# A change to a kernel

A Trainium2 kernel in raw Bass. Each change is traced through the code before it is run; then its result is given, and at the end why.

## The inputs

From the reference program:

~~~python
D_MODEL = 1024
BATCH = 1
SEQ = 256
DEPTH = 2
PL_DIM = 256
N_EVEN = (DEPTH + 1) // 2
N_ODD = DEPTH // 2
CONV_A_WIDTH = D_MODEL
CONV_A_KERNEL = 3
GDN_HEADS = 8
GDN_HEAD_DIM = 128
GDN_WIDTH = GDN_HEADS * GDN_HEAD_DIM
GDN_CONV_KERNEL = 4
GDN_CHUNK = 64
HGRN_HEAD_DIM = 128
HGRN_WIDTH = 2 * D_MODEL
HGRN_HEADS = HGRN_WIDTH // HGRN_HEAD_DIM
HGRN_CHUNK = 32
EVEN_IN = 4 * CONV_A_WIDTH + 4 * GDN_WIDTH + 2 * GDN_HEADS
EVEN_MIX = CONV_A_WIDTH + GDN_WIDTH
ODD_IN = 4 * HGRN_WIDTH
ODD_MIX = HGRN_WIDTH
DEEPNORM_ALPHA = (2.0 * DEPTH) ** 0.25
DEEPNORM_BETA = (8.0 * DEPTH) ** -0.25
NORM_EPS = 1e-5
DEPTH_2 = 1
N_MIXERS = 3
RMS_EPS = 1e-6
BLOCK = 128
NEG = -1e30
SWA_HEAD_DIM = 64
SWA_HEADS = D_MODEL // SWA_HEAD_DIM
SWA_KV_HEADS = SWA_HEADS // 8
SWA_GROUP = SWA_HEADS // SWA_KV_HEADS
WINDOW = 128
SB_HEAD_DIM = 64
SB_HEADS = D_MODEL // SB_HEAD_DIM
RET_QK_DIM = 256
RET_HEADS = D_MODEL // RET_QK_DIM
RET_V_DIM = 2 * RET_QK_DIM
D_FF = 4 * D_MODEL
def setup_inputs(seed=0):
    out = dict(first_inputs(seed))
    for name, value in second_inputs(seed + 1).items():
        if name != "x":
            out[name + "_2"] = value
    return out
def setup_inputs(seed=0):
    import zlib
    import numpy as np
    out = dict(_drawn_inputs(seed))
    spreads = {}
    factors = {'gdn_norm_g': 8.0,
     'lower_bounds': 8.0,
     'hgrn_norm_g': 8.0,
     'attn_norm_2': 6.432,
     'mlp_norm_2': 9.416,
     'final_norm_2': 8.113,
     'swa_sinks_2': 8.0}
    for name, (base, spread) in spreads.items():
        noise = np.random.default_rng([zlib.crc32(name.encode()), seed]).standard_normal(out[name].shape)
        drawn = base * np.exp(spread * noise) if base else spread * noise
        out[name] = __import__('jax').numpy.asarray(drawn.astype(out[name].dtype))
    for name, factor in factors.items():
        out[name] = (out[name] * factor).astype(out[name].dtype)
    return out
~~~

## The kernel

This version passes the check below. Parts that the changes do not touch are left out, as marked.

~~~python
from contextlib import ExitStack
import concourse.bass as bass
from concourse import mybir
F32 = mybir.dt.float32
F32R = mybir.dt.float32r
I32 = mybir.dt.int32
ALU = mybir.AluOpType
ACT = mybir.ActivationFunctionType
AX_X = mybir.AxisListType.X
P = 128
T = 256
NT = T // P
D = 1024
KT = D // P
COLS = 512
RAWK = 4
SPLK = 2
NRAW = 6
NSPL = 6
AHEAD = 5
GH = 8
HH = 16
AH = 16
AD = 64
ALPHA = 4.0 ** 0.25
EPS = 1e-5
RMS_EPS = 1e-6
LEVELS = [1, 2, 4, 8, 16, 32, 64]
STACK_A = 96
CONV_A, LB, LNG, LNB, ATTN, MLPN, GDNG, HGRNG, STACK_B = 0, 24, 56, 72, 88, 96, 104, 105, 106
C_ID, C_UPTO, C_AFTER, C_ONES = 0, P, 2 * P, 3 * P
# ... lines 32 to 34 left out
C_DIST = C_PICK + len(LEVELS) * P // 2
# ... lines 36 to 39 left out
GD_PARTS = ("gd_k", "gd_q", "gd_v", "gd_z")
GD_COLUMNS = {"gd_q": 0, "gd_k": 1, "gd_v": 2, "gd_z": 3}
HG_PARTS = ("hg_f", "hg_q", "hg_v", "hg_z")
HG_COLUMNS = {"hg_q": 0, "hg_f": 1, "hg_v": 2, "hg_z": 3}
SKEW = 10
# ... lines 45 to 48 left out
def load_list():
    def chunks(name, first, n):
        return [(name, first + i, 0, half) for i in range(n) for half in range(2)]
    def out_projection(name):
        first = [(name, c, 0, half) for c in range(2) for half in range(2)]
# ... lines 54 to 63 left out
LOADS = load_list()
SPLITS = 2 * len(LOADS)
FIRST_SPLIT = {}
UNITS_DONE = {}
for _n, (_name, _i, _g, _half) in enumerate(LOADS):
    FIRST_SPLIT.setdefault((_name, _i, _g), 2 * _n)
# ... lines 70 to 74 left out
for _i in range(HH // 2):
    UNITS_DONE[("qf", _i)] = UNITS_DONE[("hg_q", _i)]
    UNITS_DONE[("vz", _i)] = UNITS_DONE[("hg_z", _i)]
GROUPS = [("x_t", 0), ("x_t", 1)] + [(name, p) for p in range(GH // 2) for name in ("gd_kq", "gd_vz")] + [("hcbz", j) for j in range(KT)]
GROUPS += [("out_even", 0), ("out_even", 1)]
# ... lines 80 to 86 stand in the diff
    PAIR[_g] = _last if _g[0] == "score" and _g[1] > 0 else 1 - _last
    BEFORE[_g] = _used[PAIR[_g]]
    _used[PAIR[_g]] += 1
    _last = PAIR[_g]
TURNED = {g: i + 1 for i, g in enumerate(g for g in GROUPS if g not in UNITS_DONE)}
# ... lines 92 to 94 left out
GDN_AT = {GDN_FIRST[half] + n: (half, s) for half in range(2) for s, n in enumerate(GDN_BEHIND)}
Q_SPREAD = 128.0
PE_STEPS = [(s, g) for s in range(GSTEPS) for g in range(2) if (s, g) not in ((17, 1), (18, 0))]
DVE_STEPS = PE_STEPS
def pe_step(half, s, g):
# ... lines 100 to 105 stand in the diff
def build(nc, a, consts, out):
    with ExitStack() as ctx:
        def sem(name):
            return ctx.enter_context(nc.semaphore(name))
        def sb(name, shape, dt=F32, stack=ctx):
            return stack.enter_context(nc.sbuf_tensor(name, shape, dt))
        raw = sb("raw", [P, NRAW, SPLK * COLS])
        whi = sb("whi", [P, NSPL, SPLK * COLS], F32R)
        wlo = sb("wlo", [P, NSPL, SPLK * COLS], F32R)
        con = sb("con", [P, C_ALL])
        colA = sb("colA", [P, STACK_A])
        colB = sb("colB", [P, STACK_B])
        lbc = sb("lbc", [P, 7, HH])
        xtok = sb("xtok", [P, NT, D])
        x_hi = sb("x_hi", [P, KT, T], F32R)
        x_lo = sb("x_lo", [P, KT, T], F32R)
        ya_hi = sb("ya_hi", [P, KT, T], F32R)
        ya_lo = sb("ya_lo", [P, KT, T], F32R)
        with ExitStack() as ph:
# ... lines 125 to 131 stand in the diff
        ident = con[:, C_ID:C_ID + P]
        upto = con[:, C_UPTO:C_UPTO + P]
        after = con[:, C_AFTER:C_AFTER + P]
        ones = con[:, C_ONES:C_ONES + P]
# ... lines 136 to 138 left out
        ndist = con[:, C_DIST:C_DIST + 3 * P]
# ... lines 140 to 174 left out
        zt = sb("zt", [P, NT, D])
        gb = sb("gb", [P, 2, D])
        eg = sb("eg", [P, 2, COLS])
        xf = sb("xf", [P, 2, 2 * T])
        ptk = sb("ptk", [P, NT, T])
        p_hi = sb("p_hi", [P, NT, T], F32R)
        p_lo = sb("p_lo", [P, NT, T], F32R)
        stats = sb("stats", [P, NT, 2, 6])
        mv = sb("mv", [P, NT, 4])
        root = sb("root", [P, T])
        with ExitStack() as ph:
# ... lines 186 to 196 stand in the diff
            hi, lo, b = ((ya_hi, ya_lo, 0), (yb_hi, yb_lo, 8))[c // 2] if c < 4 else (ac_hi, ac_lo, 16)
            return hi[:, 4 * c - b:4 * c - b + 4, :], lo[:, 4 * c - b:4 * c - b + 4, :]
        DB = [[ctx.enter_context(nc.psum_tensor(f"dense{i}{j}", [P, 512], F32)) for j in range(2)] for i in range(2)]
        SB = [ctx.enter_context(nc.psum_tensor(f"bank{i}", [P, 512], F32)) for i in range(4)]
# ... lines 201 to 204 left out
        split_used = sem("split_used")
# ... lines 206 to 212 left out
        sinks_loaded = sem("sinks_loaded")
# ... lines 214 to 232 left out
        x_ready = sem("x_ready")
# ... lines 234 to 261 left out
        r_done = sem("r_done")
# ... lines 263 to 298 left out
        hg_hi = sem("hg_hi")
        hg_ready = sem("hg_ready")
        att_in = sem("att_in")
        att_neg = sem("att_neg")
# ... lines 303 to 308 stand in the diff
        att_hi = sem("att_hi")
        att_ready = sem("att_ready")
        relu_done = sem("relu_done")
        a_hi_done = sem("a_hi_done")
        a_ready = sem("a_ready")
        final_done = sem("final_done")
        vec_chain, act_chain = sem("vec_chain"), sem("act_chain")
        def pair_of(name, i):
            return DB[PAIR[(name, i)]]
        def unit_slot(u):
            return raw[:, u % NRAW, :]
        def weights(c, part):
            name, i, g, half = c
            k0 = (g * KT + half * RAWK + part * SPLK) * P
            def rows(w, n=SPLK):
# ... lines 324 to 326 left out
            if name in GD_COLUMNS:
                first = (4 + GD_COLUMNS[name]) * D + i * 2 * P
                return wide(a["w_in_even"][0][:, first:first + 2 * P])
            if name == "hcbz":
                return rows(a["w_in_even"][0][:, 0:4 * D]).rearrange("p k (s c) -> p k s c", s=4)[:, :, :, i * P:(i + 1) * P]
            if name in HG_COLUMNS:
                first = HG_COLUMNS[name] * 2 * D + i * 2 * P
                return wide(a["w_in_odd"][0][:, first:first + 2 * P])
            if name == "pl":
                return a["w_pl"][i][part * P:(part + 1) * P, :].rearrange("(k p) c -> p k c", p=P)
            tensor, layer, col = {"out_even": ("w_out_even", 0, i), "out_odd": ("w_out_odd", 0, i), "gate": ("w_pl_gate", i // 2, i % 2),
                                  "q_att": ("swa_w_qkv_2", 0, i), "o_att": ("swa_w_o_2", 0, i),
                                  "up": ("mlp_w_up_2", 0, i), "down": ("mlp_w_down_2", 0, i)}[name]
            w = a[tensor][layer]
            return rows(w[:, col * COLS:(col + 1) * COLS])
        ready_at = []
        total = [0] * NRAW
# ... lines 344 to 349 stand in the diff
            def load_x(c):
                cols = slice(c * COLS, (c + 1) * COLS)
                for i in range(NT):
                    sp.dma_start(xtok[:, i, cols], a["x"][0, i * P:(i + 1) * P, cols]).then_inc(x_loaded[c], 16)
            load_x(0)
            for u in range(SPLITS):
                c, part, slot = LOADS[u // 2], u % 2, u % NRAW
                if u == 1:
                    load_x(1)
                if u == NRAW:
                    for row, name in ((CONV_A, "conv_a_w"), (LB, "lower_bounds"), (LNG, "ln_g"), (LNB, "ln_b"), (ATTN, "attn_norm_2"),
                                      (MLPN, "mlp_norm_2"), (GDNG, "gdn_norm_g"), (HGRNG, "hgrn_norm_g")):
# ... lines 362 to 376 left out
                elif c[0] == "hcbz":
                    d, w = dst.rearrange("p (k s c) -> p k s c", k=SPLK, s=4), weights(c, part)
                    for k in range(SPLK):
                        sp.dma_start(d[:, k], w[:, k]).then_inc(raw_ready[slot], 16)
                else:
                    w = weights(c, part)
                    sp.dma_start(dst.rearrange("p (k c) -> p k c", k=w.shape[1]), w).then_inc(raw_ready[slot], 16)
            for i in range(NT):
                sp.wait_ge(final_done, 2 * i + 1)
                sp.dma_start(out[0, i * P:(i + 1) * P, 0:COLS], zt[:, i, 0:COLS]).then_inc(stored, 16)
        @block.gpsimd
# ... lines 388 to 397 stand in the diff
                    pool.wait_ge(split_used, u - NSPL + 1)
                slot, half = u % NSPL, SPLK * COLS // 2
                first = half if u < FIRST_SPLIT[("up", 0, 0)] else 0
                if first:
                    pool.tensor_tensor(wlo[:, slot, 0:half], unit_slot(u)[:, 0:half], whi[:, slot, 0:half].bitcast(F32), ALU.subtract)
                pool.tensor_tensor(wlo[:, slot, first:2 * half], unit_slot(u)[:, first:2 * half], whi[:, slot, first:2 * half].bitcast(F32),
                                   ALU.subtract).then_inc(lo_done, 1)
                beside = u - FIRST_SPLIT[("q_att", 1, 0)] - AHEAD
# ... lines 406 to 411 left out
        def _(pe):
            at = {"unit": 0}
# ... lines 414 to 440 left out
            def token_unit(name, i, q, xh, xl, start, stop):
                wh, wl = unit_ready()
                bank = pair_of(name, i)
                for kk in range(SPLK):
                    k = q * SPLK + kk
                    for t in range(NT):
                        tok = slice(t * P, (t + 1) * P)
# ... lines 448 to 450 left out
            def dense_feature(name, i, q, xh, xl):
                feature_unit(name, i, q, xh, xl).then_inc(split_used, 1)
            def transposes(name, first, src, source_ready, counts, halves=range(2)):
                for c in halves:
                    pe.wait_ge(source_ready, counts[c])
                    group_start(name, first + c)
                    bank = pair_of(name, first + c)
                    for b in range(2):
                        for j in range(2):
                            for t in range(NT):
                                k = 4 * c + 2 * b + j
                                last = pe.transpose(bank[b][:, j * T + t * P:j * T + (t + 1) * P], src[:, t, k * P:(k + 1) * P], ident)
                    last.then_inc(turned, 1)
            def token_half(u, bank, t, q, xh, xl, start, stop):
                wh, wl = unit_ready(u)
                tok = slice(t * P, (t + 1) * P)
                for kk in range(SPLK):
                    k = q * SPLK + kk
                    last = three(bank[:, :], (xh[:, k, tok], xl[:, k, tok]), (wh[:, kk, :], wl[:, kk, :]),
                                 start=start and kk == 0, stop=stop and kk == SPLK - 1)
                return last
# ... lines 472 to 484 left out
            def layer_tail(layer):
                first = at["unit"] - SKEW
# ... lines 487 to 502 left out
                for k in range(2):
                    wh, wl = unit_ready(first + 16 + k)
                    for t in range(NT):
                        tok = slice(t * P, (t + 1) * P)
# ... lines 507 to 564 left out
            def gd_dense(n):
                p, part, half = n // 8, GD_PARTS[n // 2 % 4], n % 2
# ... lines 567 to 584 left out
            def unit(g_buf, u):
# ... lines 586 to 588 left out
            def gdn(half, s):
                for g in range(2):
# ... lines 591 to 593 left out
                    tok = slice(g * P, (g + 1) * P)
# ... lines 595 to 698 left out
            def hg_dense(g):
                p, part, half = g // 8, HG_PARTS[g // 2 % 4], g % 2
# ... lines 701 to 708 left out
                if g == 1:
                    last.then_inc(split_used, 2)
                elif g != 2:
                    last.then_inc(split_used, 1)
            def hg_levels(p, k):
                par, s = p % 2, LEVELS[k - 1]
# ... lines 715 to 737 left out
            def hg_out(p):
                par = p % 2
# ... lines 740 to 784 left out
            for q in range(4):
                wh, wl = unit_ready()
                for kk in range(SPLK):
                    k = q * SPLK + kk
                    for t in range(2):
                        cols = slice(t * P, (t + 1) * P)
                        three(bank[0][:, t * T:(t + 1) * T], (wh[:, kk, cols], wl[:, kk, cols]), (x_hi[:, k, :], x_lo[:, k, :]),
                              start=(k == 0 and t == 0), stop=(k == KT - 1))
                        last = three(bank[1][:, t * P:(t + 1) * P], (x_hi[:, k, cols], x_lo[:, k, cols]),
                                     (wh[:, kk, 2 * P:3 * P], wl[:, kk, 2 * P:3 * P]), start=(k == 0 and t == 0), stop=(k == KT - 1))
                last.then_inc(split_used, 1)
            def o_unit(c, q):
                if q == 0:
# ... lines 798 to 803 stand in the diff
                    if t == 0:
                        pe.wait_ge(att_in, 4)
                    if t == 4:
                        pe.wait_ge(att_in, 6)
                    group_start("score", t)
                    bank = pair_of("score", t)
                    for j in range(2):
                        part = slice(j * AD, (j + 1) * AD)
                        pe.matmul(bank[j][:, 0:T], qa[part, t, P:T], ka[part, t // 4, :], start=True, stop=True)
                        last = pe.matmul(bank[j][:, T:T + P], qa[part, t, 0:P], ka[part, t // 4, 0:P], start=True, stop=True)
# ... lines 814 to 838 stand in the diff
                    for j in range(2):
                        part = slice(j * AD, (j + 1) * AD)
                        probs = pt[:, r % 2, :]
                        pe.matmul(SB[r % 2][part, 0:P], va[:, 0, v], probs[:, (4 + j) * P:(5 + j) * P], start=True, stop=True)
# ... lines 843 to 859 stand in the diff
            for g in range(4):
                for c in range(2):
                    if g == 0:
                        group_start("down", c)
                    for q in range(4):
# ... lines 865 to 868 left out
                        bank = pair_of("down", c)
                        for kk in range(SPLK):
                            for t in range(NT):
                                tok = slice(t * P, (t + 1) * P)
# ... lines 873 to 875 left out
                        last.then_inc(split_used, 1)
        @block.scalar
        def _(act):
            raised = {}
            at = {"unit": 0}
            def link(ins, sem_=act_chain):
                ins.then_inc(sem_, 1)
                settle(sem_)
            def settle(sem_):
                raised[id(sem_)] = raised.get(id(sem_), 0) + 1
                act.wait_ge(sem_, raised[id(sem_)])
# ... lines 887 to 890 left out
            def split_until(end):
                while at["unit"] < min(end, SPLITS):
                    u = at["unit"]
                    act.wait_ge(raw_ready[u % NRAW], ready_at[u])
                    if u >= NSPL:
                        act.wait_ge(split_used, u - NSPL + 1)
                        act.wait_ge(lo_done, u - NSPL + 1)
                    act.activation(whi[:, u % NSPL, :], unit_slot(u), ACT.Copy).then_inc(hi_done, 1)
                    at["unit"] += 1
            def group_ready(name, i):
                if (name, i) in UNITS_DONE:
                    act.wait_ge(split_used, UNITS_DONE[(name, i)])
                else:
                    act.wait_ge(turned, TURNED[(name, i)])
            def take_hi(src, hi, base, parts=range(4)):
                for b in parts:
                    act.wait_ge(xf_done, base + b + 1)
                    act.activation(hi[:, 2 * b:2 * b + 2, :], src[:, b % 2, :].rearrange("p (k t) -> p k t", k=2), ACT.Copy).then_inc(xhi_done, 1)
                    settle(xhi_done)
            def take_p(layer):
                act.wait_ge(p_t, layer + 1)
                act.activation(p_hi[:, :, :], SB[0][:, :].rearrange("p (k t) -> p k t", k=2), ACT.Copy).then_inc(p_hi_done, 1)
                settle(p_hi_done)
            def load_rows(layer):
                act.dma_start(ptk[:, :, :], a["p"][layer, 0].rearrange("(t p) c -> p t c", p=P)).then_inc(p_loaded, 16)
                act.dma_start(gb[:, 0, :], a["ln_g"][layer:layer + 1, :].broadcast_to([P, D])).then_inc(norm_rows, 16)
                act.dma_start(gb[:, 1, :], a["ln_b"][layer:layer + 1, :].broadcast_to([P, D])).then_inc(norm_rows, 16)
            def rstd(n, eps):
# ... lines 919 to 921 left out
                act.activation(mv[:, :, 2:3], mv[:, :, 2:3], ACT.Exp, scale=-0.5).then_inc(rstd_done, 1)
# ... lines 923 to 926 left out
            act.dma_start(gate_rows[:, 0, :], a["a_log"][0:1, :].broadcast_to([P, GH])).then_inc(rows_loaded, 16)
            act.dma_start(gate_rows[:, 1, :], a["dt_bias"][0:1, :].broadcast_to([P, GH])).then_inc(rows_loaded, 16)
# ... lines 929 to 934 left out
            act.activation(tail_hi[:, :, :], tail_w[:, :, :], ACT.Copy).then_inc(tail_split, 1)
            settle(tail_split)
            def gates():
                act.wait_ge(tail_turned, 1)
                act.activation(gt[:, 0:2, :, :].rearrange("p s t h -> p t s h"),
                    SB[1][:, T:T + 32].rearrange("p (t s h) -> p t s h", t=2, s=2), ACT.Copy).then_inc(tail_copied, 1)
# ... lines 941 to 944 left out
                act.activation(gate_rows[:, 0, :], gate_rows[:, 0, :], ACT.Exp).then_inc(gates_tanh, 1)
# ... lines 946 to 948 left out
                act.activation(gt[:, 4, :, :], gt[:, 4, :, :], ACT.Ln, bias=1.0).then_inc(gates_log, 1)
                settle(gates_log)
                tables(SILU_TABLES)
            PART = {"k": (0, GH, 0), "q": (1, 0, 1), "v": (2, 2 * GH, 0)}
            def conv_taps(p, part):
                si, col, b = PART[part]
# ... lines 955 to 986 left out
            def gdn(half, s):
                for g in range(2):
# ... lines 989 to 998 left out
                    if s == 18:
                        act.wait_ge(gdn_vector, dve_step(half, 17, 0))
                        hh = 4 * half + 2 * g
                        link(act.activation(B[:, :].rearrange("p (h t) -> p h t", h=2), qT[:, hh:hh + 2, :], ACT.Square,
                                            scale=(EPS * P * Q_SPREAD) ** 0.5))
# ... lines 1004 to 1113 left out
            def x2_high(layer, c, t):
                act.wait_ge(x2_turned, part_count(layer, c, t))
                bank, tok = pair_of(OUT[layer], c)[t], slice(t * P, (t + 1) * P)
# ... lines 1117 to 1124 left out
            def layer_end(layer):
                first = FIRST_SPLIT[(OUT[layer], 0, 0)]
# ... lines 1127 to 1152 left out
            def hg_forget(p):
# ... lines 1154 to 1158 left out
                for i in range(2):
                    h, cols = 2 * p + i, slice(i * T, (i + 1) * T)
                    act.activation(bank[:, cols], fth[:, cols], ACT.Identity, scale=lbc[:, 5, h:h + 1], bias=lbc[:, 4, h:h + 1]).then_inc(hg_decay, 1)
# ... lines 1162 to 1169 left out
            def hg_value(p):
# ... lines 1171 to 1173 left out
                act.activation(vtok[:, p % 2, :], pair_of("vz", p)[0][:, :], ACT.Copy).then_inc(hg_v, 1)
# ... lines 1175 to 1188 left out
            def hg_root(p):
# ... lines 1190 to 1192 left out
                act.activation(SB[3][:, :], SB[3][:, :], ACT.Exp, scale=-0.5).then_inc(hg_rs, 1)
                settle(hg_rs)
                tables(SILU_TABLES)
            def hg_high(p):
                act.wait_ge(hg_y, p + 1)
                hi = (ya_hi, yb_hi)[p // 4]
                act.activation(hi[:, 2 * (p % 4):2 * (p % 4) + 2, :], SB[3][:, :].rearrange("p (h t) -> p h t", h=2), ACT.Copy).then_inc(hg_hi, 1)
# ... lines 1200 to 1221 left out
            load_rows(1)
            layer_end(1)
            split_until(FIRST_SPLIT[("q_att", 0, 0)] + 1 + AHEAD)
            rstd(0, RMS_EPS)
# ... lines 1226 to 1258 stand in the diff
                bank = pair_of("up", c)
                for b in range(2):
                    act.wait_ge(relu_done, 2 * c + b + 1)
                    link(act.activation(bank[b][:, :], bank[b][:, :], ACT.Square))
                    act.activation(act_tiles(c)[0][:, 2 * b:2 * b + 2, :], bank[b][:, :].rearrange("p (k t) -> p k t", k=2), ACT.Copy).then_inc(a_hi_done, 1)
                    settle(a_hi_done)
            split_until(SPLITS)
            for i in range(NT):
                act.wait_ge(mean_done, 3 + i)
                link(act.activation(mv[:, i, 2:3], mv[:, i, 1:2], ACT.Ln, bias=RMS_EPS))
                act.activation(mv[:, i, 2:3], mv[:, i, 2:3], ACT.Exp, scale=-0.5).then_inc(rstd_done, 1)
                settle(rstd_done)
            act.wait_ge(final_done, 2)
            act.dma_start(out[0, 0:P, COLS:D], zt[:, 0, COLS:D]).then_inc(stored, 16)
            act.wait_ge(final_done, 4)
            act.dma_start(out[0, P:T, COLS:D], zt[:, 1, COLS:D]).then_inc(stored, 16)
            act.wait_ge(stored, 64)
        @block.vector
        def _(vec):
            raised = {}
            def link(ins, sem_=vec_chain):
                ins.then_inc(sem_, 1)
                settle(sem_)
            def settle(sem_):
                raised[id(sem_)] = raised.get(id(sem_), 0) + 1
                vec.wait_ge(sem_, raised[id(sem_)])
            def group_ready(name, i):
                if (name, i) in UNITS_DONE:
                    vec.wait_ge(split_used, UNITS_DONE[(name, i)])
                else:
                    vec.wait_ge(turned, TURNED[(name, i)])
            def free(name, i):
                vec.sem_inc(pair_free[PAIR[(name, i)]], 1)
            def take(name, first, src, hi, lo, base, gain=None, offset=None, parts=range(4)):
                def low(b):
                    vec.wait_ge(xhi_done, base + b + 1)
                    vec.tensor_tensor(lo[:, 2 * b:2 * b + 2, :], src[:, b % 2, :].rearrange("p (k t) -> p k t", k=2),
                        hi[:, 2 * b:2 * b + 2, :].bitcast(F32), ALU.subtract).then_inc(x_ready, 1)
                    settle(x_ready)
                for b in parts:
                    c, half = b // 2, b % 2
                    if half == 0:
                        group_ready(name, first + c)
                    bank = pair_of(name, first + c)[half]
                    if gain is None:
                        vec.tensor_copy(src[:, b % 2, :], bank[:, :]).then_inc(xf_done, 1)
                        settle(xf_done)
                    else:
                        for j in range(2):
                            k = 2 * b + j
                            o, i_ = src[:, b % 2, j * T:(j + 1) * T], bank[:, j * T:(j + 1) * T]
                            sig = xf_done if j else vec_chain
                            if offset is None:
                                link(vec.tensor_scalar(o, i_, colB[:, gain + k:gain + k + 1], None, ALU.mult), sig)
                            else:
                                link(vec.tensor_scalar(o, i_, colB[:, gain + k:gain + k + 1], colB[:, offset + k:offset + k + 1],
                                    ALU.mult, ALU.add), sig)
                    if half == 1:
                        free(name, first + c)
                    if b > parts[0]:
                        low(b - 1)
                low(parts[-1])
# ... lines 1321 to 1323 left out
            vec.tensor_tensor(tail_lo[:, :, :], tail_w[:, :, :], tail_hi[:, :, :].bitcast(F32), ALU.subtract).then_inc(tail_low, 1)
# ... lines 1325 to 1328 left out
            def gates():
# ... lines 1330 to 1339 left out
                vec.scalar_tensor_tensor(gt[:, 5, :, :], gt[:, 5, :, :], -1.0,
                    gate_rows[:, 0, :].unsqueeze(1).broadcast_to([P, NT, GH]), ALU.mult, ALU.mult).then_inc(gates_ready, 1)
# ... lines 1342 to 1389 left out
            def gdn(half, s):
                for g in range(2):
# ... lines 1392 to 1448 left out
                    elif s == 19:
# ... lines 1450 to 1453 left out
                        vec.scalar_tensor_tensor(o_gated[g].rearrange("p (h t) -> p h t", h=2), A[:, :].rearrange("p (h t) -> p h t", h=2),
                            colB[:, GDNG:GDNG + 1], szb[:, hh:hh + 2, :], ALU.mult, ALU.mult).then_inc(gdn_vector, 1)
# ... lines 1456 to 1460 left out
            def gdn_low(half):
                for g in range(2):
                    vec.wait_ge(gdn_hi, 2 * half + g + 1)
                    hh = 4 * half + 2 * g
                    vec.tensor_tensor(yb_lo[:, hh:hh + 2, :], VB[:, g, :].rearrange("p (h t) -> p h t", h=2),
                        yb_hi[:, hh:hh + 2, :].bitcast(F32), ALU.subtract).then_inc(gdn_ready, 1)
# ... lines 1467 to 1482 left out
            def ya_low(j):
                vec.wait_ge(ya_hi_done, j + 1)
                vec.tensor_tensor(ya_lo[:, j, :], pair_of("hcbz", j)[1][:, 0:T], ya_hi[:, j, :].bitcast(F32), ALU.subtract).then_inc(ya_ready, 1)
                settle(ya_ready)
                free("hcbz", j)
            for n in range(GD_STEPS):
# ... lines 1489 to 1492 left out
                if n == 12:
                    vec.wait_ge(stack_t, 2)
                    vec.tensor_copy(colB[:, :], SB[2][:, 0:STACK_B]).then_inc(cols_taken, 1)
# ... lines 1496 to 1523 left out
            def take_p(layer):
                vec.wait_ge(p_hi_done, layer + 1)
                vec.tensor_tensor(p_lo[:, :, :], SB[0][:, :].rearrange("p (k t) -> p k t", k=2), p_hi[:, :, :].bitcast(F32),
                    ALU.subtract).then_inc(p_ready, 1)
# ... lines 1528 to 1546 stand in the diff
                if squares:
                    link(vec.tensor_tensor(mv[:, :, 3:4], mv[:, :, 0:1], mv[:, :, 0:1], ALU.mult))
                    vec.tensor_tensor(mv[:, :, 1:2], mv[:, :, 1:2], mv[:, :, 3:4], ALU.add).then_inc(mean_done, 1)
                    settle(mean_done)
            def out_residual(layer, t):
                for c in range(2):
                    if t == 0:
                        vec.wait_ge(out_half, 2 * layer + c + 1)
                    else:
                        vec.wait_ge(split_used, FIRST_SPLIT[(OUT[layer], 0, 0)] + 14 + 2 * c)
                    bank, cols = pair_of(OUT[layer], c)[t], slice(c * COLS, (c + 1) * COLS)
                    link(vec.scalar_tensor_tensor(bank[:, :], xtok[:, t, cols], ALPHA, bank[:, :], ALU.mult, ALU.add))
# ... lines 1559 to 1570 left out
            def ln_low(layer, t):
                for c in range(2):
                    vec.wait_ge(ln_hi, part_count(layer, t, c))
                    four_, tok = slice(4 * c, 4 * c + 4), slice(t * P, (t + 1) * P)
                    vec.tensor_tensor(ya_lo[:, four_, tok], pair_of(OUT[layer], c)[t][:, :].rearrange("p (k t) -> p k t", k=4),
                        ya_hi[:, four_, tok].bitcast(F32), ALU.subtract).then_inc(ln_ready, 1)
                    settle(ln_ready)
            def gated(layer, c, t):
                n = 2 * c + t
                vec.wait_ge(gate_tanh, 4 * layer + n + 1)
                vec.wait_ge(split_used, FIRST_SPLIT[("pl", layer, 0)] + 2)
# ... lines 1582 to 1586 left out
            def x2_low(layer, c, t):
                vec.wait_ge(x2_hi, part_count(layer, c, t))
                bank, tok = pair_of(OUT[layer], c)[t], slice(t * P, (t + 1) * P)
# ... lines 1590 to 1639 left out
            def level(p, k):
                s, par = LEVELS[k - 1], p % 2
# ... lines 1642 to 1658 left out
            for g in range(HG_STEPS):
# ... lines 1660 to 1665 left out
                for p in range(HH // 2):
# ... lines 1667 to 1671 left out
                    if r == 14:
                        vec.wait_ge(hg_sq, p + 1)
                        vec.wait_ge(hg_z, p + 1)
                        vec.scalar_tensor_tensor(yg[:, :], SB[3][:, :], colB[:, HGRNG:HGRNG + 1], szo[:, p % 2, :], ALU.mult, ALU.mult).then_inc(hg_yg, 1)
# ... lines 1676 to 1680 left out
                    if r == 17:
# ... lines 1682 to 1684 left out
                        vec.tensor_tensor(lo[:, tiles, :], SB[3][:, :].rearrange("p (h t) -> p h t", h=2), hi[:, tiles, :].bitcast(F32),
                            ALU.subtract).then_inc(hg_ready, 1)
# ... lines 1687 to 1691 left out
            def queries(c):
                group_ready("q_att", c)
                bank = pair_of("q_att", c)
                for b in range(2):
                    vec.scalar_tensor_tensor(qa[:, 4 * c + 2 * b:4 * c + 2 * b + 2, :], bank[b][:, :].rearrange("p (k t) -> p k t", k=2),
                        AD ** -0.5, root[:, :].unsqueeze(1).broadcast_to([P, 2, T]), ALU.mult, ALU.mult).then_inc(att_in, 1)
                    settle(att_in)
                free("q_att", c)
# ... lines 1700 to 1702 left out
            group_ready("kv_att", 0)
            bank = pair_of("kv_att", 0)
            vec.tensor_tensor(ka[:, :, :], bank[0][:, :].rearrange("p (k t) -> p k t", k=2),
                root[:, :].unsqueeze(1).broadcast_to([P, 2, T]), ALU.mult).then_inc(att_in, 1)
            settle(att_in)
            link(vec.tensor_scalar(va[:, 0, :], bank[1][:, 0:P], mv[:, 0, 2:3], None, ALU.mult))
# ... lines 1709 to 1755 stand in the diff
                group_ready("up", c)
                bank = pair_of("up", c)
                for b in range(2):
                    tiles = bank[b][:, :].rearrange("p (k t) -> p k t", k=2)
                    vec.scalar_tensor_tensor(tiles, tiles, 0.0, root[:, :].unsqueeze(1).broadcast_to([P, 2, T]), ALU.max, ALU.mult).then_inc(relu_done, 1)
                    settle(relu_done)
                hi, lo = act_tiles(c)
                for b in range(2):
                    vec.wait_ge(a_hi_done, 2 * c + b + 1)
                    two = slice(2 * b, 2 * b + 2)
                    vec.tensor_tensor(lo[:, two, :], bank[b][:, :].rearrange("p (k t) -> p k t", k=2), hi[:, two, :].bitcast(F32),
                        ALU.subtract).then_inc(a_ready, 1)
                    settle(a_ready)
                free("up", c)
            for c in range(2):
                group_ready("down", c)
                for i in range(NT):
                    o = xtok[:, i, c * COLS:(c + 1) * COLS]
                    link(vec.tensor_tensor(o, o, pair_of("down", c)[i][:, :], ALU.add))
                    part_stats(c, i)
                    if c == 1:
                        link(vec.bn_aggr(mv[:, i, 0:2], stats[:, i, :, :].rearrange("p c s -> p (c s)")))
                        vec.scalar_tensor_tensor(mv[:, i, 1:2], mv[:, i, 0:1], mv[:, i, 0:1], mv[:, i, 1:2], ALU.mult, ALU.add).then_inc(mean_done, 1)
                        settle(mean_done)
            vec.wait_ge(norm_rows, 80)
            for i in range(NT):
                vec.wait_ge(rstd_done, 3 + i)
                for c in range(2):
                    cols = slice(c * COLS, (c + 1) * COLS)
                    vec.scalar_tensor_tensor(zt[:, i, cols], xtok[:, i, cols], mv[:, i, 2:3], gb[:, 0, cols], ALU.mult, ALU.mult).then_inc(final_done, 1)
# ... lines 1786 to 1826 left out
~~~

## The check

Each version is built for the chip and then run in the instruction-level simulator with its race detector on. The run must end, and the outputs must be finite and agree with the reference within bounds. A version can fail by a data race, a semaphore race, a deadlock, NaN or inf, wrong values, a read of memory that it has not written, or a refusal by the build. The simulator fills memory that was never written with NaN and refuses most reads of bytes that still belong to an earlier tile. The race detector takes semaphore waits and drains, with what follows from them, as order. Queue order serves between TensorE's matmuls and transposes, except in the row-tile case below; on another engine it does not order a compute instruction's write after an earlier compute instruction's read, whatever the distance. It also counts as data races, when nothing orders them, two engines on one PSUM bank and 32-partition quadrant, reads included; two matmuls from different row tiles of one tiling mode into one bank and quadrant; and two Pool instructions in which different Q7 cores both read or both write the same 16 partitions, the cores being counted from each operand's start partition. A wait on an engine's compute instruction covers its earlier compute instructions. Most reads of SBUF or PSUM bytes last written under another tensor's name are refused, padding included.

## Change 1, to the kernel above

~~~diff
--- before.py
+++ after.py
@@ -80,7 +80,7 @@
 GROUPS += [(name, p) for p in range(HH // 2) for name in ("qf", "vz")]
 GROUPS += [("out_odd", 0), ("out_odd", 1)]
 GROUPS += [("q_att", 0), ("kv_att", 0), ("q_att", 1)] + [("score", t) for t in range(8)]
-GROUPS += [("o_att", 0), ("o_att", 1), ("mlp_t", 0), ("mlp_t", 1)] + [("up", c) for c in range(8)] + [("down", 0), ("down", 1)]
+GROUPS += [("o_att", 0), ("o_att", 1)] + [("up", c) for c in range(8)] + [("down", 0), ("down", 1)]
 PAIR, BEFORE = {}, {}
 _used, _last = [0, 0], 1
 for _g in GROUPS:
@@ -100,6 +100,7 @@
     return half * len(PE_STEPS) + PE_STEPS.index((s, g)) + 1
 def dve_step(half, s, g):
     return half * len(DVE_STEPS) + DVE_STEPS.index((s, g)) + 1
+LG = 3 * P + 2
 OUT = ("out_even", "out_odd")
 def part_count(layer, first, second):
     return 4 * layer + 2 * first + second + 1
@@ -125,7 +126,7 @@
             qT = sb("qT", [P, GH, T], stack=ph)
             kT = sb("kT", [P, GH, T], stack=ph)
         with ExitStack() as ph:
-            lg = sb("lg", [P, 3, 6 * P], stack=ph)
+            lg = sb("lg", [P, 3, 2 * LG], stack=ph)
             pt = sb("pt", [P, 2, 6 * P], stack=ph)
         yb_hi = sb("yb_hi", [P, GH, T], F32R)
         yb_lo = sb("yb_lo", [P, GH, T], F32R)
@@ -186,11 +187,9 @@
             qa = sb("qa", [P, KT, T], stack=ph)
             ka = sb("ka", [P, 2, T], stack=ph)
             va = sb("va", [P, 2, P], stack=ph)
-            dg = sb("dg", [P, 2, 4 * P], stack=ph)
             rsum = sb("rsum", [P, 2, 4], stack=ph)
             sink_row = sb("sink_row", [P, AH], stack=ph)
-            nsink = sb("nsink", [P, AH], stack=ph)
-            st_att = sb("st_att", [P, 2, 4, 4], stack=ph)
+            st_att = sb("st_att", [P, 2, 2, 4], stack=ph)
         ac_hi = sb("ac_hi", [P, 16, T], F32R)
         ac_lo = sb("ac_lo", [P, 16, T], F32R)
         def act_tiles(c):
@@ -303,6 +302,12 @@
         att_exp = sem("att_exp")
         att_t = sem("att_t")
         att_pt = sem("att_pt")
+        att_pt_first = sem("att_pt_first")
+        att_sink = sem("att_sink")
+        o_half = sem("o_half")
+        mlp_turned = sem("mlp_turned")
+        mlp_hi = sem("mlp_hi")
+        mlp_ready = sem("mlp_ready")
         att_scale = sem("att_scale")
         att_root = sem("att_root")
         att_o = sem("att_o")
@@ -344,6 +349,8 @@
         for u in range(SPLITS):
             total[u % NRAW] += 16 * {"kv_att": 6, "hcbz": 2}.get(LOADS[u // 2][0], 1)
             ready_at.append(total[u % NRAW])
+        def score_block(t, head, b):
+            return lg[:, t % 3, LG * head + (P + 1) * b:LG * head + (P + 1) * b + P]
         block = ctx.enter_context(nc.Block())
         @block.sync
         def _(sp):
@@ -388,10 +395,11 @@
         def _(pool):
             def scales(t):
                 pool.wait_ge(att_root, t + 1)
-                if t - 1 > 0:
-                    pool.wait_ge(att_t, t - 1)
-                pool.tensor_tensor(dg[:, t % 2, :].rearrange("p (u c) -> p u c", u=4), ident.unsqueeze(1).broadcast_to([P, 4, P]),
-                                   rsum[:, t % 2, :].unsqueeze(2).broadcast_to([P, 4, P]), ALU.mult).then_inc(att_scale, 1)
+                for first, n in ((0, 2), (2, 1)):
+                    o = bass.AP(lg, (t % 3) * 2 * LG + first * (P + 1), [[3 * 2 * LG, P], [LG, 2], [P + 1, n], [1, P]])
+                    scale = rsum[:, t % 2, first:first + 2].unsqueeze(2).unsqueeze(3).broadcast_to([P, 2, n, P])
+                    ins = pool.tensor_tensor(o, o, scale, ALU.mult)
+                ins.then_inc(att_scale, 1)
             for u in range(SPLITS):
                 pool.wait_ge(hi_done, u + 1)
                 if u >= NSPL:
@@ -798,6 +806,13 @@
                     group_start("o_att", c)
                 pe.wait_ge(att_ready, 2 * q + 2)
                 token_unit("o_att", c, q, ya_hi, ya_lo, q == 0, q == 3).then_inc(split_used, 1)
+            def mlp_transposes(c, t):
+                pe.wait_ge(r_done, 2 * t + c + 1)
+                bank = pair_of("o_att", c)[t]
+                for j in range(4):
+                    k = 4 * c + j
+                    last = pe.transpose(bank[:, j * P:(j + 1) * P], xtok[:, t, k * P:(k + 1) * P], ident)
+                last.then_inc(mlp_turned, 1)
             dense_feature("q_att", 1, 0, x_hi, x_lo)
             for t in range(11):
                 if t < 8:
@@ -814,25 +829,23 @@
                     last.then_inc(turned, 1)
                 if t < 3:
                     dense_feature("q_att", 1, t + 1, x_hi, x_lo)
-                if t == 6:
-                    o_unit(0, 0)
-                if t in (8, 9):
-                    o_unit(t - 8, 9 - t)
+                if t in (6, 8, 9, 10):
+                    o_unit(t // 9, {6: 0, 8: 1, 9: 0, 10: 1}[t])
                 if 2 <= t < 10:
                     r = t - 2
-                    pe.wait_ge(att_exp, r + 1)
                     pe.wait_ge(att_scale, r + 1)
                     if r > 0:
                         pe.wait_ge(att_pt, r)
+                        pe.wait_ge(att_pt_first, r)
                     for j in range(6):
                         b = SB[2][:, j * P:(j + 1) * P] if j < 4 else SB[3][:, (j - 4) * P:(j - 3) * P]
-                        head, tile, block = (j // 2, 0, j % 2) if j < 4 else (j - 4, 1, 2)
-                        last = pe.matmul(b, lg[:, r % 3, (3 * head + block) * P:(3 * head + block + 1) * P],
-                                         dg[:, r % 2, (2 * tile + head) * P:(2 * tile + head + 1) * P], start=True, stop=True)
+                        head, block_ = (j // 2, j % 2) if j < 4 else (j - 4, 2)
+                        last = pe.transpose(b, score_block(r, head, block_), ident)
                     last.then_inc(att_t, 1)
                 if t >= 3:
                     r = t - 3
                     pe.wait_ge(att_pt, r + 1)
+                    pe.wait_ge(att_pt_first, r + 1)
                     if r - 1 > 0:
                         pe.wait_ge(att_ready, r - 1)
                     v = slice((r // 4) * AD, (r // 4 + 1) * AD)
@@ -843,17 +856,28 @@
                         pe.matmul(SB[r % 2][part, P:T], va[:, 0, v], probs[:, 2 * j * P:(2 * j + 1) * P], start=True, stop=False)
                         last = pe.matmul(SB[r % 2][part, P:T], va[:, 1, v], probs[:, (2 * j + 1) * P:(2 * j + 2) * P], start=False, stop=True)
                     last.then_inc(att_o, 1)
-            for c, q in ((1, 1), (0, 2), (0, 3), (1, 2), (1, 3)):
-                o_unit(c, q)
-                if (c, q) == (1, 2):
-                    transposes("mlp_t", 0, xtok, r_done, [2], range(1))
+            first = at["unit"]
+            at["unit"] += 4
+            for t, c, q in ((0, 0, 2), (0, 1, 2), (0, 0, 3), (0, 1, 3), (1, 0, 2), (1, 0, 3), (1, 1, 2), (1, 1, 3)):
+                pe.wait_ge(att_ready, 2 * q + 2)
+                last = token_half(first + 2 * c + q - 2, pair_of("o_att", c)[t], t, q, ya_hi, ya_lo, False, q == 3)
+                if t == 1:
+                    last.then_inc(split_used, 1)
+                elif q == 3:
+                    last.then_inc(o_half, 1)
+                if (t, c, q) == (1, 0, 2):
+                    mlp_transposes(0, 0)
+                if (t, c, q) == (1, 0, 3):
+                    mlp_transposes(1, 0)
+                if (t, c, q) == (1, 1, 2):
+                    mlp_transposes(0, 1)
             for c in range(8):
                 for q in range(4):
                     if c == 0:
-                        pe.wait_ge(x_ready, 4 + q + 1)
+                        pe.wait_ge(mlp_ready, 3 + q // 2)
                     dense_feature("up", c, q, x_hi, x_lo)
                     if c == 0 and q == 0:
-                        transposes("mlp_t", 0, xtok, r_done, [2, 4], range(1, 2))
+                        mlp_transposes(1, 1)
                 if c == 0:
                     pe.wait_ge(rstd_done, 2)
                     root_row()
@@ -1226,33 +1250,52 @@
             act.dma_start(sink_row[:, :], a["swa_sinks_2"][0:1, :].broadcast_to([P, AH])).then_inc(sinks_loaded, 16)
             act.dma_start(gb[:, 0, :], a["final_norm_2"].rearrange("(o n) -> o n", o=1).broadcast_to([P, D])).then_inc(norm_rows, 16)
             split_until(FIRST_SPLIT[("q_att", 1, 0)] + AHEAD)
+            def sinks(t):
+                rows = lg[:, t % 3, :].rearrange("p (h c) -> p h c", h=2)[:, :, P:2 * P + 2:P + 1]
+                act.activation(rows, sink_row[:, 2 * t:2 * t + 2].unsqueeze(2).broadcast_to([P, 2, 2]), ACT.Copy, scale=-1.0).then_inc(att_sink, 1)
+                settle(att_sink)
+            act.wait_ge(sinks_loaded, 16)
+            for t in range(3):
+                sinks(t)
             for t in range(11):
                 if t < 4:
                     split_until(FIRST_SPLIT[("q_att", 1, 0)] + t + 1 + AHEAD)
                 if t < 8:
                     act.wait_ge(att_neg, t + 1)
-                    if t - 1 > 0:
-                        act.wait_ge(att_scale, t - 1)
                     for r in range(4):
                         head, tile = r % 2, r // 2
-                        part = lg[:, t % 3, 3 * head * P + tile * T:3 * head * P + T + tile * P]
-                        act.activation(part, part, ACT.Exp, bias=st_att[:, t % 2, 1, r:r + 1], accum_out=st_att[:, t % 2, 3, r:r + 1]).then_inc(act_chain, 1)
-                        settle(act_chain)
-                    act.activation(st_att[:, t % 2, 2, :], st_att[:, t % 2, 2, :], ACT.Exp).then_inc(att_exp, 1)
-                    settle(att_exp)
+                        part = lg[:, t % 3, LG * head:LG * head + 2 * P + 1] if tile == 0 else lg[:, t % 3, LG * head + 2 * P + 1:LG * (head + 1)]
+                        act.activation(part, part, ACT.Exp, bias=st_att[:, t % 2, 0, r:r + 1], scale=-1.0,
+                                       accum_out=st_att[:, t % 2, 1, r:r + 1]).then_inc(att_exp, 1)
+                        settle(att_exp)
+                    if t + 3 < 8:
+                        sinks(t + 3)
                 if 2 <= t < 10:
                     act.wait_ge(att_t, t - 1)
                     if t - 3 > 0:
                         act.wait_ge(att_o, t - 3)
-                    link(act.activation(pt[:, t % 2, 0:4 * P], SB[2][:, :], ACT.Copy))
-                    act.activation(pt[:, t % 2, 4 * P:6 * P], SB[3][:, 0:2 * P], ACT.Copy).then_inc(att_pt, 1)
-                    settle(att_pt)
+                    act.activation(pt[:, t % 2, 4 * P:6 * P], SB[3][:, 0:2 * P], ACT.Copy).then_inc(att_pt_first, 1)
+                    settle(att_pt_first)
                 if t >= 3:
                     act.wait_ge(att_o, t - 2)
                     act.activation(ya_hi[:, t - 3, :], SB[(t - 3) % 2][:, 0:T], ACT.Copy).then_inc(att_hi, 1)
                     settle(att_hi)
+            split_until(FIRST_SPLIT[("o_att", 0, 0)] + 8)
+            def mlp_high(c, t):
+                act.wait_ge(mlp_turned, 2 * t + c + 1)
+                bank, tok = pair_of("o_att", c)[t], slice(t * P, (t + 1) * P)
+                for j in range(4):
+                    k = 4 * c + j
+                    link(act.activation(x_hi[:, k, tok], bank[:, j * P:(j + 1) * P], ACT.Copy, scale=colB[:, MLPN + k:MLPN + k + 1]),
+                         mlp_hi if j == 3 else act_chain)
+            mlp_high(0, 0)
+            split_until(FIRST_SPLIT[("up", 0, 0)] + 1)
+            mlp_high(1, 0)
+            split_until(FIRST_SPLIT[("up", 0, 0)] + 2)
+            mlp_high(0, 1)
+            split_until(FIRST_SPLIT[("up", 0, 0)] + 4)
+            mlp_high(1, 1)
             split_until(FIRST_SPLIT[("up", 0, 0)] + AHEAD)
-            take_hi(xf, x_hi, 4)
             rstd(1, RMS_EPS)
             for c in range(8):
                 split_until(FIRST_SPLIT[("up", c, 0)] + 4 + AHEAD)
@@ -1528,19 +1571,6 @@
                 settle(p_ready)
             def part_stats(c, i):
                 link(vec.bn_stats(stats[:, i, c, :], xtok[:, i, c * COLS:(c + 1) * COLS]))
-            def residual(name, alpha, turn=None):
-                for c in range(2):
-                    group_ready(name, c)
-                    bank = pair_of(name, c)
-                    for i in range(NT):
-                        o = xtok[:, i, c * COLS:(c + 1) * COLS]
-                        vec.scalar_tensor_tensor(o, o, alpha, bank[i][:, :], ALU.mult, ALU.add).then_inc(r_done, 1)
-                        settle(r_done)
-                    free(name, c)
-                    if turn is not None:
-                        turn(c)
-                    for i in range(NT):
-                        part_stats(c, i)
             def row_stats(squares):
                 for i in range(NT):
                     link(vec.bn_aggr(mv[:, i, 0:2], stats[:, i, :, :].rearrange("p c s -> p (c s)")), mean_done if i and not squares else vec_chain)
@@ -1709,47 +1739,77 @@
             vec.tensor_scalar(va[:, 1, :], bank[1][:, P:2 * P], mv[:, 1, 2:3], None, ALU.mult).then_inc(att_in, 1)
             settle(att_in)
             free("kv_att", 0)
-            vec.wait_ge(sinks_loaded, 16)
-            link(vec.tensor_scalar(nsink[:, :], sink_row[:, :], -1.0, None, ALU.mult))
             def scores(t):
                 group_ready("score", t)
                 bank = pair_of("score", t)
                 par = t % 2
                 if t - 2 > 0:
                     vec.wait_ge(att_t, t - 2)
+                rows = lg[:, t % 3, :].rearrange("p (h c) -> p h c", h=2)
                 for j in range(2):
-                    link(vec.scalar_tensor_tensor(lg[:, t % 3, 3 * j * P:3 * (j + 1) * P], ndist, 2.0 ** (-8.0 * (2 * t + j + 1) / AH),
-                        bank[j][:, 0:3 * P], ALU.mult, ALU.add))
+                    blocks = bass.AP(lg, (t % 3) * 2 * LG + j * LG, [[3 * 2 * LG, P], [P + 1, 3], [1, P]])
+                    link(vec.scalar_tensor_tensor(blocks, ndist.rearrange("p (b c) -> p b c", b=3), -2.0 ** (-8.0 * (2 * t + j + 1) / AH),
+                        bank[j][:, 0:3 * P].rearrange("p (b c) -> p b c", b=3), ALU.mult, ALU.subtract))
                 free("score", t)
-                rows = lg[:, t % 3, :].rearrange("p (h c) -> p h c", h=2)
-                link(vec.tensor_reduce(st_att[:, par, 0, 0:2], rows[:, :, 0:2 * P], AX_X, ALU.max))
-                link(vec.tensor_reduce(st_att[:, par, 0, 2:4], rows[:, :, 2 * P:3 * P], AX_X, ALU.max))
-                two = [x[:, 2 * t:2 * t + 2].unsqueeze(1).broadcast_to([P, 2, 2]) for x in (sink_row, nsink)]
-                mx, ng, ex = [st_att[:, par, i, :].rearrange("p (b h) -> p b h", b=2) for i in range(3)]
-                link(vec.scalar_tensor_tensor(ng, mx, -1.0, two[1], ALU.mult, ALU.min))
-                vec.tensor_tensor(ex, two[0], ng, ALU.add).then_inc(att_neg, 1)
+                vec.wait_ge(att_sink, t + 1)
+                link(vec.tensor_reduce(st_att[:, par, 0, 0:2], rows[:, :, 0:2 * P + 1], AX_X, ALU.min))
+                vec.tensor_reduce(st_att[:, par, 0, 2:4], rows[:, :, 2 * P + 1:LG], AX_X, ALU.min).then_inc(att_neg, 1)
                 settle(att_neg)
             def scales(t):
                 par = t % 2
-                vec.wait_ge(att_exp, t + 1)
-                link(vec.tensor_tensor(st_att[:, par, 3, :], st_att[:, par, 3, :], st_att[:, par, 2, :], ALU.add))
+                vec.wait_ge(att_exp, 4 * t + 4)
                 if t - 1 > 0:
                     vec.wait_ge(att_scale, t - 1)
-                vec.reciprocal(rsum[:, par, :], st_att[:, par, 3, :]).then_inc(att_root, 1)
+                vec.reciprocal(rsum[:, par, :], st_att[:, par, 1, :]).then_inc(att_root, 1)
                 settle(att_root)
-            for t in range(13):
-                if t >= 5:
-                    r = t - 5
-                    vec.wait_ge(att_hi, r + 1)
-                    vec.tensor_tensor(ya_lo[:, r, :], SB[r % 2][:, 0:T], ya_hi[:, r, :].bitcast(F32), ALU.subtract).then_inc(att_ready, 1)
-                    settle(att_ready)
+            def probs_turned(t):
+                vec.wait_ge(att_t, t + 1)
+                if t - 1 > 0:
+                    vec.wait_ge(att_o, t - 1)
+                vec.tensor_copy(pt[:, t % 2, 0:4 * P], SB[2][:, :]).then_inc(att_pt, 1)
+                settle(att_pt)
+            for t in range(12):
                 if t < 8:
                     scores(t)
                 if 1 <= t < 9:
                     scales(t - 1)
+                if 2 <= t < 10:
+                    probs_turned(t - 2)
+                if t >= 4:
+                    r = t - 4
+                    vec.wait_ge(att_hi, r + 1)
+                    vec.tensor_tensor(ya_lo[:, r, :], SB[r % 2][:, 0:T], ya_hi[:, r, :].bitcast(F32), ALU.subtract).then_inc(att_ready, 1)
+                    settle(att_ready)
                 if t == 3:
                     queries(1)
-            residual("o_att", 1.0, turn=lambda c: take("mlp_t", 0, xf, x_hi, x_lo, 4, MLPN, parts=range(2 * c, 2 * c + 2)))
+            def o_residual(c, t):
+                if t == 0:
+                    vec.wait_ge(o_half, c + 1)
+                else:
+                    vec.wait_ge(split_used, FIRST_SPLIT[("o_att", 0, 0)] + 6 + 2 * c)
+                o = xtok[:, t, c * COLS:(c + 1) * COLS]
+                vec.tensor_tensor(o, o, pair_of("o_att", c)[t][:, :], ALU.add).then_inc(r_done, 1)
+                settle(r_done)
+            def mlp_low(c, t):
+                vec.wait_ge(mlp_hi, 2 * t + c + 1)
+                bank, tok = pair_of("o_att", c)[t], slice(t * P, (t + 1) * P)
+                for j in range(4):
+                    k = 4 * c + j
+                    link(vec.scalar_tensor_tensor(x_lo[:, k, tok], bank[:, j * P:(j + 1) * P], colB[:, MLPN + k:MLPN + k + 1],
+                        x_hi[:, k, tok].bitcast(F32), ALU.mult, ALU.subtract), mlp_ready if j == 3 else vec_chain)
+                if t == 1:
+                    free("o_att", c)
+            o_residual(0, 0)
+            o_residual(1, 0)
+            mlp_low(0, 0)
+            o_residual(0, 1)
+            mlp_low(1, 0)
+            o_residual(1, 1)
+            mlp_low(0, 1)
+            mlp_low(1, 1)
+            for c in range(2):
+                for i in range(NT):
+                    part_stats(c, i)
             row_stats(True)
             take_root_row(2)
             for c in range(8):
~~~

### Trace

1. Hunks in order.
- GROUPS drops ("mlp_t",0/1); PAIR, BEFORE and TURNED are recomputed.
- LG = 3P+2 = 386. lg is [P,3,772]: per head b0 at 0..127, sink column 128, b1 at 129..256, sink column 257, b2 at 258..385.
- dg and nsink go; st_att becomes [P,2,2,4].
- New semaphores: att_pt_first, att_sink, o_half, mlp_turned, mlp_hi, mlp_ready.
- Pool scales lg in place through a hand-built AP.
- PE transposes scaled probabilities into SB[2], SB[3]; o_att units are reordered; the mlp transposes go into the o_att banks.
- ACT writes sinks, runs Exp with scale -1, copies half of pt, and runs mlp_high.
- DVE writes negated scores, takes the min, copies the other half of pt, and runs o_residual and mlp_low.

2. lg layout. `[:, :, P:2 * P + 2:P + 1]` picks columns 128 and 257. The tile 0 slice 0..256 holds b0, one sink and b1; tile 1 is 257..385, sink and b2. The DVE blocks lie at j*386 + 129*b, so they miss the sinks. Size: lg grows by 4*3*4 = 48 bytes, while dg (4096 bytes) and nsink go. Space closes.

3. Sign. Scores are written as ndist*(-slope) - bank, which negates the old ndist*slope + bank. Sink columns hold -sink. The minimum is -(max of score and sink), so Exp(-x + min) = exp(score - max). accum_out includes the sink term once per tile: tile 0 columns 0..256 contain one sink, tile 1 another. rsum entry r = head + 2*tile. Values agree with the old formula.

4. Pool AP. First pass: first=0, n=2, offset slot*772, dims [772*3,P],[386,2],[129,2],[1,128]: b0 and b1 of both heads. rsum[:, par, 0:2] indexes heads, broadcast [P,2,2,P]. Second pass: first=2, offset 258, n=1, rsum 2:4. Correct blocks. The partition step is one row, 2316. The three free dims beside the partition dim fit. The two Pool instructions touch disjoint columns; each core reads and writes its own partitions, and the last one increments. A wait on it covers the earlier one.

5. lg slot reuse, slot t%3. Does DVE scores(3) overwrite data PE still reads? `if t - 2 > 0: vec.wait_ge(att_t, t - 2)`: t=3 waits att_t>=1, transposes of step 0 complete, which covers Pool's scaling (PE waited att_scale) and Exp. Closed. sinks(t+3) on ACT writes slot t%3 right after Exp t: columns 128 and 257 only. Exp t's read is settled by att_exp. DVE's min read of those columns is before att_neg, which ACT waited for. Pool does not touch sink columns; PE transposes only the blocks. Sinks 3 are therefore safe while Pool scales the same slot. The DVE min for t=3 waits att_sink>=4, which comes at the end of ACT's t=0. Closed.

6. Does lg begin by sharing memory with a phase holding qT and kT? lg sits in an ExitStack reused by address with other tensors; sinks(0..2) now write lg on ACT before the first scores. The old first writer was DVE after score groups. Which bytes does the block at the qT phase or the qa/ka phase share with lg? The `with ExitStack() as ph:` around qT frees qT and kT, then lg, pt alias, then yb_hi is allocated once these are freed too. At sinks(0), ACT has passed `layer_end(1)` and `rstd(0, RMS_EPS)`, which depends on DVE statistics after layer 1. GDN users of aliased bytes were all consumed before layer_end(1); their HGRN successors under that alias, if any, feed layer 1. ACT's waits in layer_end(1) follow the out_odd products. pt's first writer, ACT, becomes two engines at later points. Closed by dependence, with the alias users in left-out lines.

7. st_att parity. DVE scores(t) writes st_att[par,0]; readers are Exp of t-2. DVE scales(t-2) waited att_exp >= 4(t-2)+4 in iteration t-1, before scores(t). Exp accum row 1 parity: Exp t writes row 1 while the reciprocal of t-2 read it. The old ACT wait on att_scale, t-1 is removed. ACT waits att_neg>=t+1; scores(t) follows scales(t-2) in DVE order: att_root settles in iteration t-1, then scores(t) in iteration t. So att_neg t+1 covers it. rsum parity: the reciprocal for t waits att_scale>=t-1, i.e. Pool t-2 done. Closed.

8. pt parity and SB[2], SB[3]. DVE probs_turned waits att_t>=t+1 and att_o>=t-1; PE's next transpose waits att_pt>=r and att_pt_first>=r. PE att_o reads wait on both. ACT writes columns 4P..6P, DVE 0..4P. SB[2] is read by DVE alone, SB[3] by ACT alone. att_o for `t - 3 > 0`: ACT iteration t handles r=t-2 and needs att_o>=r-1=t-3; matching.

9. Deadlock through DVE order? DVE iteration t: scores(t), scales(t-1), probs_turned(t-2), ya_lo(t-4). PE iteration t: score t, transposes of t-2, attention output t-3, which waits att_ready>=t-4 when t>=5. DVE ya_lo(r) comes at iteration r+4. PE at t=5 needs att_ready>=1: ya_lo(0) in DVE iteration 4, after probs_turned(2), which needs PE transposes from iteration 4. Closed. PE o_unit at t=6 (0,0) waits att_ready>=2: ya_lo(1), DVE iteration 5, needing probs_turned(3) from PE iteration 5, and scores(5). Closed. t=8: o_unit(0,1), att_ready>=4: ya_lo(3) in iteration 7, probs_turned(5) from PE iteration 7. At 9, (1,0), and 10, (1,1): met already. DVE scores(7) before that needs PE score 7, iteration 7. DVE iteration 4 scores(4) requires att_t>=2, PE iteration 3. Closed.

10. Pair use during o_unit. o_att 0 starts at t=6 within PE before score 7. Which pair? The eight scores toggle: q_att1's neighbour rules give PAIR = _last for score t>0, so all scores share one pair, and o_att 0 takes the other; o_att 1 then takes the scores' pair, started at t=9 after score 7. Its group_start waits for frees. Then up 0 takes o_att 0's pair and waits its free: mlp_low(0,1) on DVE.

11. LOADS order: unit offsets. PE consumes (0,0),(0,1),(1,0),(1,1), then first+2c+q-2 gives c=0 q=2,3; c=1 q=2,3. Does load_list match? Its lines are left out, but half 0/1 holds two q parts each under SPLK: chunk (c,0,half) yields units q=2*half+part. The old PE order was (0,0),(1,0),(0,1),(1,1),(0,2),(0,3),(1,2),(1,3). The printed t==6, t==8, t==9 calls give (0,0),(0,1),(1,0), so the old order as written here is wrong.

12. Correction: `o_unit(t - 8, 9 - t)` gives (0,1) at t=8 and (1,0) at t=9, then (1,1). Old and new consume the same unit order, so the load list still matches. split_used rises in t=1 order units 4,5,6,7, matching the release order. `token_half` passes start False, continuing groups opened by q=0.

13. Residual counts. o_half is 1 for c=0, 2 for c=1. For t=1, +6+2c: +6 after (1,0,3), +8 after (1,1,3). r_done runs (0,0),(1,0),(0,1),(1,1), equal to 2t+c+1 = 1..4. mlp_turned, mlp_hi and mlp_ready run in the same order. Transposes overwrite pair[t] after its residual read; at t=0 the other bank is still accumulating, and no bank is shared. ACT then DVE on one bank is ordered by mlp_hi.

14. Cycle at up 0? PE's q=0 needs mlp_ready>=3, i.e. mlp_low(0,1), and the o_att 0 free behind it; both need mlp_turned 3, issued before. mlp_transposes(1,1) comes after q=0; q=2 needs mlp_ready 4. ACT splits up+0 and up+1 before mlp_high(0,1), up+2 and up+3 before mlp_high(1,1). Unit up+3 is o_att+11 and needs split_used o_att+6, reached. In the loop ACT splits to q_att1+9 = o_att+5, enough for four o_units. No cycle.

15. x_hi and x_lo rewrites follow all q_att and kv products through scores and r_done. Both token halves of k=0..3 are written by mlp_ready 3, and each new name has its writer. Gain is applied in both mlp_high and mlp_low. Statistics follow all four residuals.

16. Weighing: no fault follows from the printed lines. The riskiest access is lg in slot t%3, where ACT refills sinks while Pool scales between them; the byte columns are disjoint, and `vec.wait_ge(att_t, t - 2)` with `vec.wait_ge(att_sink, t + 1)` close reuse. Pool's left-out call sites and address sharing of lg leave a residue of doubt. The forecast is that the check is passed.

Verdict before the run: it passes the check (chance of passing: 79 in 100).

### Result

The version passed the check. It also gave the right result on a Trainium2 chip.

## Why change 1 passed

A near version failed with a data race:

~~~text
RaceCondition: Single-core race (core 0)
READ(lg) without proper synchronization with prior op WRITE(lg) which is Activation instruction #505, but this READ is only synchronized with Activation instructions through #504.
Prior Instruction I-10439 : ACT Activation wait:S[att_exp]>=16 out=[dt.float32@lg_set+128:[[2316, 128], [386, 2], [129, 2]]] in=[dt.float32@sink_row_set+12:[[16, 128], [1, 2], [0, 2]], 0, -1, 0] func=ActivationFunctionType.Copy  update:S[att_sink]++1
[cut]
~~~

From that version to this one:

~~~diff
--- before.py
+++ after.py
@@ -396,8 +396,8 @@
             def scales(t):
                 pool.wait_ge(att_root, t + 1)
-                rows = lg[:, t % 3, :].rearrange("p (h c) -> p h c", h=2)
-                for first, n, col in ((0, 2 * P + 1, 0), (2 * P + 2, P, 2)):
-                    o = rows[:, :, first:first + n]
-                    ins = pool.tensor_tensor(o, o, rsum[:, t % 2, col:col + 2].unsqueeze(2).broadcast_to([P, 2, n]), ALU.mult)
+                for first, n in ((0, 2), (2, 1)):
+                    o = bass.AP(lg, (t % 3) * 2 * LG + first * (P + 1), [[3 * 2 * LG, P], [LG, 2], [P + 1, n], [1, P]])
+                    scale = rsum[:, t % 2, first:first + 2].unsqueeze(2).unsqueeze(3).broadcast_to([P, 2, n, P])
+                    ins = pool.tensor_tensor(o, o, scale, ALU.mult)
                 ins.then_inc(att_scale, 1)
             for u in range(SPLITS):
~~~

The tightest place is the sink refill. After the four Exps of pair t, ACT runs `sinks(t + 3)`, which rewrites columns 128 and 257 of each head in slot t%3. Pool's `scales(t)` works in the same slot. It waits for `att_root`, which the DVE raises after `vec.wait_ge(att_exp, 4 * t + 4)`, so from t = 3 on ACT is ordered for Pool only through the last Exp. From t = 3 on the refill comes after that, and nothing orders it with Pool.

The access pattern keeps it right: `[P + 1, n], [1, P]` from offset `first * (P + 1)` takes columns 0..127 and 129..256, then 258..385, skipping both sinks.

The near version scaled `(0, 2 * P + 1, 0)`, columns 0..256 in one run, sink column 128 included. Its message fits t = 3: the ACT write waits `att_exp>=16`, lands at `lg_set+128` with steps 386 and 129, and is instruction #505, while the reader is synchronized only through #504. The part of the message shown does not name the reader, but only the lines of Pool's `scales` differ between the failing and the passing version, so it is `scales(3)`.

The deciding rule comes from the message and the check: in SBUF a read needs order, by semaphore waits and drains, with another engine's write, unless the bytes differ. DVE's minimum, which does read the sinks, has `vec.wait_ge(att_sink, t + 1)`.

The trace in hindsight. The forecast was right. Steps 4 and 5 decided it: Pool touches only the blocks, ACT refills only columns 128 and 257, and step 16 names this pair as the riskiest. The near run confirms that at t = 3 no semaphore stands between them. One sentence of step 11 is false, the one that gives the old PE order as (0,0),(1,0),(0,1),(1,1); the removed code gives (0,0), (0,1), (1,0), (1,1), as the end of that step and step 12 correct. Step 10's "The eight scores toggle" is false too: `PAIR` repeats `_last` for scores 1 to 7, so all eight share one pair, as the same sentence goes on to say. Step 1's halves of `pt` are not halves: ACT copies two of its six blocks and DVE four. Step 12's "the load list still matches" follows from the unchanged unit order, since the diff leaves `load_list` alone. Step 6 rests on left-out lines for lg's earlier address sharers. The pass settles that doubt for the simulator, and the correct chip run agrees.

To carry over. When one engine refills part of a buffer that another engine is still scaling in place with no semaphore between them, list the exact columns each access pattern covers and check that the pattern skips the refilled ones.
